# A change to a kernel

A Trainium2 kernel in Tile. Each change is traced through the code before it is run; then its result is given, and at the end why.

## The inputs

From the reference program:

~~~python
D_MODEL = 1024
BATCH = 1
SEQ = 2048
DEPTH = 2
DEC_BATCH = 8
DEC_SEQ = 4
PAST_LEN = 16384
PAGE_SIZE = 128
N_MIXERS = 2
N_ATTN_LAYERS = (DEPTH + 1) // 2
N_LRU_LAYERS = DEPTH // 2
N_HEADS = 8
N_KV_HEADS = 2
HEAD_DIM = D_MODEL // N_HEADS
ATTN_WIDTH = N_HEADS * HEAD_DIM
KV_WIDTH = N_KV_HEADS * HEAD_DIM
N_IDX_HEADS = 16
IDX_DIM = 64
TOPK_MAX = 256
ROPE_THETA = 500000.0
ROT_FRAC = 4
Q_BLOCK = 128
ATTN_SPLITS = (ATTN_WIDTH, KV_WIDTH, KV_WIDTH, N_IDX_HEADS * IDX_DIM, IDX_DIM, N_IDX_HEADS, ATTN_WIDTH)
IN_A = sum(ATTN_SPLITS)
LRU_WIDTH = D_MODEL
N_LRU_BLOCKS = 4
LRU_BLOCK = LRU_WIDTH // N_LRU_BLOCKS
CONV_W = 4
LRU_C = 8.0
EPS = 1e-6
POOL_SLACK = 1.25
kernel_name = "hybrid_dsa_rglru_adaln_step"
F32 = jnp.float32
~~~

The reference program's inputs, by name, type and shape:

~~~text
x_prompt: float32 [1, 2048, 1024]
x_sample: float32 [8, 4, 1024]
cache_k: float32 [1, 1280, 128, 2, 128]
cache_v: float32 [1, 1280, 128, 2, 128]
cache_idx_k: float32 [1, 1280, 128, 64]
state_conv: float32 [1, 8, 3, 1024]
state_h: float32 [1, 8, 1024]
page_table: int32 [8, 128]
c_prompt: float32 [1, 1024]
c_sample: float32 [8, 1024]
norm_g: float32 [2, 1024]
ada_w: float32 [2, 1024, 3072]
ada_b: float32 [2, 3072]
attn_w_in: float32 [1, 1024, 3664]
attn_q_norm: float32 [1, 128]
attn_k_norm: float32 [1, 128]
attn_w_out: float32 [1, 1024, 1024]
lru_w_in: float32 [1, 1024, 2048]
lru_conv_w: float32 [1, 4, 1024]
lru_conv_b: float32 [1, 1024]
lru_w_a: float32 [1, 4, 256, 256]
lru_b_a: float32 [1, 1024]
lru_w_x: float32 [1, 4, 256, 256]
lru_b_x: float32 [1, 1024]
lru_lam: float32 [1, 1024]
lru_w_out: float32 [1, 1024, 1024]
~~~

## The kernel

This version passes the check below. Parts that the changes do not touch are left out, as marked.

~~~python
import math
from contextlib import ExitStack
import numpy as np
import concourse.bass as bass
import concourse.tile as tile
from concourse import mybir
from concourse._compat import with_exitstack
F32 = mybir.dt.float32
F32R = mybir.dt.float32r
BF16 = mybir.dt.bfloat16
I32 = mybir.dt.int32
U32 = mybir.dt.uint32
# ... lines 13 to 15 left out
PSUM = bass.MemoryType.PSUM
DRAM = bass.MemoryType.DRAM
P = 128
D = 1024
S = 2048
NT = S // P
KT = D // P
H = 8
HD = 128
IH = 16
ID = 64
NB = 8
TD = 4
RS = NB * TD
# ... lines 30 to 33 left out
NEG = -1.0e30
# ... lines 35 to 47 left out
def _inv_cdf(p):
    lo, hi = -12.0, 12.0
    for _ in range(200):
# ... lines 51 to 56 left out
def _constants():
    c = {}
    r = np.arange(P)
    c["ident"] = np.eye(P, dtype=np.float32)
    c["causal"] = np.where(r[None, :] <= r[:, None], 0.0, NEG).astype(np.float32)
    z = np.zeros((P, NT), np.float32)
    cf = np.zeros((P, NT), np.float32)
    for t in range(2 * P, S):
# ... lines 65 to 74 left out
    c["s_nm"] = np.where((r[:, None] < 4) & (j4[None, :] < r[:, None]), NEG, 0.0).astype(np.float32)
# ... lines 76 to 89 left out
    for order in (
        ["ident", "causal", "tk_z", "tk_c", "tk_h", "iota9"],
# ... lines 92 to 100 left out
_ROPE_P = np.ascontiguousarray(
    _rope_table(np.arange(S)).reshape(NT, P, 64).transpose(1, 0, 2).reshape(P, NT * 64)
)
_ROPE_S = np.ascontiguousarray(np.tile(_rope_table(PAST + np.arange(TD)), (NB, 1)))
# ... lines 105 to 111 left out
def rope(k, eng, z, nh, d, tab, tmp_pool, rows=P):
# ... lines 113 to 115 left out
    t1 = tmp_pool.tile([P, nh, r], F32, tag=f"rp1_{nh * r}", name="rp1")[:rows]
    t2 = tmp_pool.tile([P, nh, r], F32, tag=f"rp2_{nh * r}", name="rp2")[:rows]
# ... lines 118 to 135 left out
def rstd(k, pool, ss, n, rows, cols, tag):
    ms = pool.tile([P, cols], F32, tag=f"ms_{tag}", name="ms")[:rows]
    rs = pool.tile([P, cols], F32, tag=f"rs_{tag}", name="rs")[:rows]
    k.nc.vector.tensor_scalar(ms, ss, 1.0 / n, EPS, ALU.mult, ALU.add)
    k.nc.gpsimd.tensor_tensor(rs, ms, k.mhalf[:rows, :cols], ALU.pow)
# ... lines 141 to 146 left out
def setup(k, ctx, tc):
# ... lines 148 to 159 left out
    nc.vector.tensor_copy(k.ident_r, k.ident)
# ... lines 161 to 169 left out
def cond_t(k, pool, pps):
# ... lines 171 to 174 left out
    nc.scalar.activation(c, c, AF.Silu, bias=0.0, scale=1.0)
    ps = pps.tile([P, 512], F32, tag="z", name="cps")
    for j in range(KT):
        nc.tensor.transpose(ps[:, j * 16 : j * 16 + 9], c[:, j * P : (j + 1) * P], k.ident[:9, :9])
# ... lines 179 to 182 left out
def ada(k, li, pool, wpool, pps):
# ... lines 184 to 186 left out
    for part, name in ((1, "s"), (0, "b"), (2, "gate")):
        for half in range(2):
# ... lines 189 to 196 left out
            rows = pool.tile([41, 512], F32, tag="mrow", name="mrow")
            nc.vector.tensor_tensor(rows, ps[:41, :], ab, ALU.add)
            if name == "s":
                g = pool.tile([41, 512], F32, tag="grow", name="grow")
                nc.scalar.dma_start(g, dram_ap(k.a["norm_g"], li * D + n0, [[0, 41], [1, 512]]))
                nc.vector.scalar_tensor_tensor(rows, rows, k.one9[:41], g, ALU.add, ALU.mult)
            sl = slice(n0, n0 + 512)
            pb = pps.tile([P, 512], F32, tag="z", name="bps")
            nc.tensor.matmul(pb[:RS], k.s_e9[:41, :], rows, start=True, stop=True)
# ... lines 206 to 209 left out
            nc.tensor.matmul(pb[:1], k.sel0[:41, 0:1], rows, start=True, stop=True)
# ... lines 211 to 213 left out
def make_h(k, x, s, b, pool, pps, tpool, eng):
# ... lines 215 to 217 left out
    nc.scalar.activation(h, x, AF.Square, bias=0.0, scale=1.0, accum_out=ss)
# ... lines 219 to 223 left out
    for c in range(2):
        ps = pps.tile([P, 4, P], F32, tag="tr", name="htr")
        for j in range(4):
            nc.tensor.transpose(ps[:, j, :], h[:, (4 * c + j) * P : (4 * c + j + 1) * P], k.ident)
        split_ps(k, hi[:, 4 * c : 4 * c + 4, :], lo[:, 4 * c : 4 * c + 4, :], ps)
    return hi, lo
def load_w(k, src, row_stride, c0, w, wpool, engs, base=0):
    nc = k.nc
    out = []
    for kk in range(0, KT, 2):
# ... lines 234 to 239 left out
        out.append((hi, lo))
# ... lines 241 to 244 left out
    mm(ps, ah, bh, start=start, stop=False)
    mm(ps, ah, bl, start=False, stop=False)
    mm(ps, al, bh, start=False, stop=stop)
def evac_in(k, gi, i, ps, pool, eng):
# ... lines 249 to 251 left out
    rows = slice(i * P, (i + 1) * P)
    if gi == 0:
# ... lines 254 to 257 left out
        nc.scalar.activation(aw, w, AF.Abs, bias=0.0, scale=1.0 / 32.0)
        sg = k.sg_all[:, i, :]
        nc.vector.tensor_scalar(sg, w, 0.0, 2.0, ALU.is_ge, ALU.mult)
        nc.vector.tensor_scalar(sg, sg, -1.0, None, ALU.add)
        rope(k, eng, z, 1, ID, tab, pool)
        nc.sync.dma_start(k.o["ik_prompt"][rows, :], z[:, 0, :])
        off, n = G0 - a, b - G0
    elif gi in (1, 2):
# ... lines 266 to 272 left out
    elif gi in (3, 4, 5):
# ... lines 274 to 276 left out
        if gi == 3:
            nc.scalar.dma_start(k.o["v_prompt"][rows, :], z[:, 2:4, :].rearrange("p h d -> p (h d)"))
        sq = pool.tile([P, nh, HD], F32, tag="sq", name="sq", bufs=1)
        nc.scalar.activation(sq, z[:, :nh, :], AF.Square, bias=0.0, scale=1.0)
# ... lines 281 to 287 left out
        if gi == 3:
            nc.sync.dma_start(k.o["k_prompt"][rows, :], z[:, :nh, :].rearrange("p h d -> p (h d)"))
# ... lines 290 to 295 left out
    nc.scalar.activation(g[:, :n], ps[:, off : off + n], AF.Silu, bias=0.0, scale=1.0)
    c0 = a + off - G0
    nc.scalar.dma_start(k.g_d[i][:, c0 : c0 + n], g[:, :n])
def sample_h(k, li, x, pool, pps, tag):
    nc = k.nc
    ss = pool.tile([P, 2], F32, tag="sh_ss", name="sh_ss")
    for half in range(2):
        junk = pool.tile([P, 512], F32, tag="u", name="junk")
        nc.scalar.activation(junk[:RS], x[half], AF.Square, bias=0.0, scale=1.0, accum_out=ss[:RS, half : half + 1])
# ... lines 305 to 314 left out
    ps = pps.tile([P, KT, RS], F32, tag="tr", name="shps")
    for j in range(KT):
        nc.tensor.transpose(ps[:, j, :], x[j // 4][:, j % 4 * P : (j % 4 + 1) * P], k.ident[:RS, :RS])
# ... lines 318 to 325 left out
    ps = pst[:RS, :]
# ... lines 327 to 329 left out
    with k.tc.high_priority(offset=AHEAD):
        sample_evac(k, gi, ps, pool)
def sample_evac(k, gi, ps, pool):
# ... lines 333 to 341 left out
    elif gi in (1, 2):
# ... lines 343 to 346 left out
    elif gi in (3, 4, 5):
# ... lines 348 to 353 left out
        nc.scalar.activation(sq, z[:, :nh, :], AF.Square, bias=0.0, scale=1.0)
# ... lines 355 to 371 left out
    nc.scalar.activation(g[:, :n], ps[:, off : off + n], AF.Silu, bias=0.0, scale=1.0)
    c0 = a + off - G0
    nc.sync.dma_start(k.sg_d[:, c0 : c0 + n], g[:, :n])
def sample_scores(k, pool, pps):
    nc = k.nc
    V = nc.vector
# ... lines 378 to 381 left out
    ps = pps.tile([P, 512], F32, tag="st", name="ptps")
    nc.tensor.transpose(ps[:, 0:8], ptf, k.ident[:8, :8])
    V.tensor_copy(k.pages, ps[:, 0:8])
    idx = pool.tile([P, 8, NB], I32, tag="s_idx", name="s_idx", bufs=1)
# ... lines 386 to 391 left out
    for o in range(2):
        for m in range(8):
            c0 = (2 * m + o) * ID
            nc.tensor.transpose(qps[:, o, m, :], qf[:, c0 : c0 + 2 * ID], k.ident[:RS, :RS])
    bd = pool.tile([P, NB, 2, TD, IH], F32, tag="bd", name="bd", bufs=1)
    V.memset(bd, 0.0)
    for par in range(2):
        pr = slice(par * 64, par * 64 + 64)
# ... lines 400 to 408 left out
    V.tensor_tensor(
        wm, k.s_w.unsqueeze(1).to_broadcast([RS, RS, IH]), k.ident[:RS, :RS].unsqueeze(2).to_broadcast([RS, RS, IH]), ALU.mult
    )
    ps = pps.tile([P, 512], F32, tag="st", name="s_wps")
    nc.tensor.matmul(ps, k.ones128[:RS], wm.rearrange("p r h -> p (r h)"), start=True, stop=True)
    wb = pool.tile([P, NB, TD * IH], F32, tag="s_wb", name="s_wb", bufs=1)
    V.tensor_copy(wb.rearrange("p b c -> p (b c)"), ps)
    ps = pps.tile([P, 512], F32, tag="st", name="s_kps")
    nc.tensor.transpose(ps[:ID, 0:RS], k.s_ki[:, 0, :], k.ident[:RS, :RS])
    kn = pool.tile([ID, RS], F32, tag="s_kn", name="s_kn", bufs=1)
    V.tensor_copy(kn, ps[:ID, 0:RS])
    ps = pps.tile([P, 512], F32, tag="sd", name="s_nps")
    for b in range(NB):
# ... lines 422 to 429 left out
    V.tensor_tensor(sn3, sn3, k.s_nm[:TD].unsqueeze(1).to_broadcast([TD, NB, TD]), ALU.add)
    rows = bass.AP(tensor=k.a["cache_idx_k"].tensor, offset=0, ap=[[1024, 1280 * 8], [1, 1024]])
    for b in range(NB):
        for e in range(8):
            raw = pool.tile([P, 1024], F32, tag="s_raw", name="s_raw")
            nc.gpsimd.indirect_dma_start(
                out=raw, out_offset=None, in_=rows, in_offset=bass.IndirectOffsetOnAxis(ap=idx[:, e, b : b + 1], axis=0)
            )
            for g in range(2):
                tp = pps.tile([P, 4, P], F32, tag="st", name="s_tp")
                for j in range(4):
                    nc.tensor.transpose(tp[:, j, :], raw[:, (g * 4 + j) * P : (g * 4 + j + 1) * P], k.ident)
# ... lines 442 to 455 left out
def sample_threshold(k, pool, pps):
    nc = k.nc
    V = nc.vector
    u, cand, m, f, keep = (pool.tile([P, RS], I32, tag=f"st_{x}", name=f"st_{x}", bufs=1) for x in "ucmfk")
    cnt = pool.tile([P, RS], F32, tag="st_cnt", name="st_cnt", bufs=1)
    cn = pool.tile([TD, RS], F32, tag="st_cn", name="st_cn", bufs=1)
    junk = pool.tile([P, P], BF16, tag="st_junk", name="st_junk", bufs=1)
# ... lines 463 to 470 left out
    def total(op, ps):
        V.tensor_tensor(cn, k.SN, fT[:TD], op)
        V.tensor_tensor(cnt[:TD], cnt[:TD], cn, ALU.add)
        nc.tensor.matmul(ps[:, 0:RS], k.ones128, cnt, start=True, stop=True)
        return ps[:, 0:RS]
    def count(op, ps):
        for r in range(RS):
            V.tensor_scalar(junk, k.SC[:, r, :], fT[:, r : r + 1], None, op, ALU.add, accum_out=cnt[:, r : r + 1])
        return total(op, ps)
    def count_top(op, ps):
        V.tensor_tensor(ge, C, fT.unsqueeze(2).to_broadcast([P, RS, 16]), op)
        V.tensor_reduce(cnt, ge, AX.X, ALU.add)
        return total(op, ps)
    def bisect(counter, ps):
        V.memset(u, 0)
        for bit in range(31, -1, -1):
            V.tensor_scalar(cand, u, top if bit == 31 else 1 << bit, None, ALU.bitwise_or)
            to_float(cand)
            V.tensor_scalar(keep, counter(ALU.is_ge, ps), TOPK - 0.5, None, ALU.is_ge)
# ... lines 490 to 494 left out
    ps = pps.tile([P, 512], F32, tag="sd", name="st_ps")
# ... lines 496 to 498 left out
    for hf in range(2):
        V.tensor_tensor(full[:, hf, :], C[:, :, hf * 8 + 7], fT, ALU.is_ge)
# ... lines 501 to 511 left out
    V.tensor_scalar(k.s_need, count(ALU.is_gt, ps4), -1.0, float(TOPK), ALU.mult, ALU.add)
def sample_select(k, pool, pps):
    nc = k.nc
    V = nc.vector
    def t32(name, n=1, dt=F32):
        return pool.tile([P, RS * n], dt, tag=f"ss_{name}", name=f"ss_{name}", bufs=1)
    thr, need = k.sT, k.s_need
    mnew = pool.tile([TD, RS, TD], F32, tag="ss_mnew", name="ss_mnew", bufs=1)
    V.tensor_tensor(
        mnew, k.SN.unsqueeze(2).to_broadcast([TD, RS, TD]), k.ident[:TD, :TD].unsqueeze(1).to_broadcast([TD, RS, TD]), ALU.mult
    )
    new = t32("new", 4)
    ps = pps.tile([P, 512], F32, tag="st", name="ss_nps")
# ... lines 525 to 528 left out
    fl = pool.tile([P, NB], I32, tag="ss_fl", name="ss_fl", bufs=1)
    pc, ph = (pool.tile([P, NB], F32, tag=f"ss_p{x}", name=f"ss_p{x}", bufs=1) for x in "ch")
# ... lines 531 to 536 left out
    for j, x in ((P, ph), (P + 1, pc)):
        V.tensor_copy(R[:, :, j].rearrange("p (b t) -> p b t", t=TD), x.unsqueeze(2).to_broadcast([P, NB, TD]))
# ... lines 539 to 542 left out
    for q in range(4):
        rr = slice(q * HR, (q + 1) * HR)
# ... lines 545 to 547 left out
        V.tensor_tensor(gt, x, bc, ALU.is_gt)
# ... lines 549 to 559 left out
        V.tensor_tensor(rank, rank, need[:, rr].unsqueeze(2).to_broadcast([P, HR, P]), ALU.is_le)
# ... lines 561 to 572 left out
    V.tensor_tensor(ngt3, new3, thr.unsqueeze(2).to_broadcast([P, RS, TD]), ALU.is_gt)
    V.tensor_tensor(neq3, new3, thr.unsqueeze(2).to_broadcast([P, RS, TD]), ALU.is_equal)
    V.tensor_tensor(run, need, teq, ALU.subtract)
    ok = t32("ok")
    for j in range(TD):
        V.scalar_tensor_tensor(ok, run, 0.5, neq3[:, :, j], ALU.is_ge, ALU.mult)
# ... lines 579 to 585 left out
    V.tensor_tensor(ms[:, :RS].rearrange("p (b t) -> p b t", t=TD), npast.rearrange("p (b t) -> p b t", t=TD), rt.to_broadcast([P, NB, TD]), ALU.mult)
    V.tensor_reduce(k.s_np, ms[:, :RS].rearrange("p (b t) -> p b t", t=TD), AX.X, ALU.add)
    V.tensor_scalar(ngt, ngt, -1.0, -NEG, ALU.add, ALU.mult)
    for j in range(TD):
        m4 = ms[:, :RS].rearrange("p (b t) -> p b t", t=TD)
        V.tensor_tensor(m4, ngt3[:, :, j].rearrange("p (b t) -> p b t", t=TD), rt.to_broadcast([P, NB, TD]), ALU.mult)
# ... lines 592 to 594 left out
    for r in range(RS):
        ge = pool.tile([P, 256], F32, tag="ss_ge", name="ss_ge")
        oh = pool.tile([P, 256], BF16, tag="ss_oh", name="ss_oh")
        V.tensor_scalar(ge, k.iota256, base[:, r : r + 1], None, ALU.is_ge)
        V.scalar_tensor_tensor(oh, k.iota256, cum[:, r : r + 1], ge, ALU.is_lt, ALU.mult)
        ps = pps.tile([P, 2, 256], F32, tag="sd", name="ss_ohps")
        for hf in range(2):
            nc.tensor.matmul(ps[:, hf, 0:130], oh[:, hf * P : (hf + 1) * P], R[:, r, :], start=True, stop=True)
        junk = pool.tile([P, P], BF16, tag="ss_junk", name="ss_junk", bufs=1)
        for hf in range(2):
            V.tensor_scalar(junk, ps[:, hf, 0:P], k.s_slot[:, hf : hf + 1], None, ALU.is_le, ALU.add, accum_out=tok[:, hf, r : r + 1])
# ... lines 606 to 610 left out
def sample_attend(k, pool, pps):
    nc = k.nc
    V = nc.vector
    scale = HD ** -0.5
    tr = {}
    for name, src in (("q", k.sq_d), ("g", k.sg_d)):
        ps = pps.tile([P, H, RS], F32, tag="st", name="sa_tp")
        for half in range(2):
            row = pool.tile([P, 512], F32, tag="sa_kT", name="sa_row")[:RS]
            nc.sync.dma_start(row, src[:, half * 512 : half * 512 + 512])
            for h in range(4):
                nc.tensor.transpose(ps[:, half * 4 + h, :], row[:, h * HD : (h + 1) * HD], k.ident[:RS, :RS])
        t = pool.tile([P, H, RS], F32, tag=f"sa_{name}T", name=f"sa_{name}T", bufs=1)
# ... lines 624 to 627 left out
    ps = pps.tile([P, 2, RS], F32, tag="st", name="sa_knp")
    for kv in range(2):
        nc.tensor.transpose(ps[:, kv, :], kn[:, kv, :], k.ident[:RS, :RS])
# ... lines 631 to 636 left out
    for b in range(NB):
        vs = {}
        bt = slice(b * TD, b * TD + TD)
# ... lines 640 to 642 left out
        s_ps = [pps.tile([P, 512], F32, tag="sd", name="sa_s") for _ in range(2)]
# ... lines 644 to 646 left out
        for t in range(TD):
            r = b * TD + t
            ktp = pps.tile([P, 2, 2, P], F32, tag="st", name="sa_ktp")
            for hf in range(2):
# ... lines 651 to 656 left out
                for kv in range(2):
                    nc.tensor.transpose(ktp[:, kv, hf, :], kr[:, kv * HD : (kv + 1) * HD], k.ident)
# ... lines 659 to 666 left out
        mask = pool.tile([P, 256], F32, tag="sa_m", name="sa_m", bufs=1)
        V.tensor_scalar(mask, k.iota256, k.s_np[:, b : b + 1], NEG, ALU.is_ge, ALU.mult)
        mx = pool.tile([P, 2], F32, tag="sa_mx", name="sa_mx")
        sm = pool.tile([P, 2], F32, tag="sa_sm", name="sa_sm")
        for kv in range(2):
            V.tensor_tensor(row[:, kv, 0:256], s_ps[kv][:, 0:256], mask, ALU.add)
            V.tensor_tensor(row[:, kv, 256:260], s_ps[kv][:, 256:260], k.s_new[:, b, :], ALU.add)
        V.tensor_reduce(mx, row, AX.X, ALU.max)
        V.tensor_scalar(mx, mx, -scale, None, ALU.mult)
        for kv in range(2):
            nc.scalar.activation(row[:, kv, :], row[:, kv, :], AF.Exp, bias=mx[:, kv : kv + 1], scale=scale, accum_out=sm[:, kv : kv + 1])
# ... lines 678 to 681 left out
        for kv in range(2):
            for hf in range(2):
                nc.tensor.transpose(pp[:, kv, hf, :], row[:, kv, hf * P : (hf + 1) * P], k.ident)
            nc.tensor.transpose(pn[:TD, kv, :], row[:, kv, 256:260], k.ident)
# ... lines 686 to 704 left out
        for kv in range(2):
            nc.tensor.transpose(ot[:, kv].rearrange("p t h -> p (t h)"), o[:, kv, :], k.ident)
# ... lines 707 to 713 left out
def phase_a(k):
    nc, tc = k.nc, k.tc
    with ExitStack() as es:
        pool = es.enter_context(tc.tile_pool(name="a_w", bufs=2))
        sp = es.enter_context(tc.tile_pool(name="a_s", bufs=1, side="right"))
        k.sT = sp.tile([P, RS], F32, tag="sT", name="sT")
        k.s_need = sp.tile([P, RS], F32, tag="s_need", name="s_need")
        k.pages = sp.tile([P, NB], F32, tag="pages", name="pages")
        k.ones128 = sp.tile([P, P], F32, tag="ones128", name="ones128")
        nc.gpsimd.memset(k.ones128, 1.0)
        k.s_rows = sp.tile([P, 2, RS], I32, tag="s_rows", name="s_rows")
        k.s_np = sp.tile([P, NB], F32, tag="s_np", name="s_np")
        k.s_new = sp.tile([P, NB, TD], F32, tag="s_new", name="s_new")
        k.s_ki = sp.tile([RS, 1, ID], F32, tag="s_ki", name="s_ki")
        k.s_w = sp.tile([RS, IH], F32, tag="s_w", name="s_w")
        wpool = es.enter_context(tc.tile_pool(name="a_wt", bufs=4))
        bc = es.enter_context(tc.tile_pool(name="a_bc", bufs=1))
        pps = es.enter_context(tc.tile_pool(name="a_ps", bufs=2, space=PSUM))
# ... lines 732 to 743 left out
        with tc.tile_pool(name="a_ada", bufs=2) as ap:
# ... lines 745 to 756 left out
        with tc.tile_pool(name="a_sc", bufs=2, side="right") as scp:
# ... lines 758 to 763 left out
        with tc.tile_pool(name="a_st", bufs=2, side="right") as ssp:
            sample_threshold(k, ssp, pps)
        with tc.tile_pool(name="a_ss", bufs=1, side="right") as ssp:
# ... lines 767 to 770 left out
        for hf in range(2):
            hs = []
            if hf == 1:
                with tc.tile_pool(name="a_ada1", bufs=1, side="right") as ap:
                    ada(k, 1, ap, wpool, pps)
                    with tc.tile_pool(name="a_sa", bufs=2, side="right") as ssp:
                        sample_attend(k, ssp, pps)
            for i in range(hf * half, (hf + 1) * half):
                x = pool.tile([P, D], F32, tag="x", name="x")
                nc.sync.dma_start(x, k.a["x_prompt"][i * P : (i + 1) * P, :])
                hs.append(make_h(k, x, s_bc, b_bc, pool, pps, tpool, nc.vector if hf else nc.gpsimd))
            for gi, (a, b) in enumerate(GROUPS):
# ... lines 783 to 785 left out
                for n in range(half):
                    i = hf * half + n
                    ps = pps.tile([P, 512], F32, tag="z", name="zps")
                    for kk in range(KT):
                        hi, lo = hs[n]
# ... lines 791 to 797 left out
def widths(n):
    out = []
    at = 0
    while n - at > 512:
        w = 384 if n - at == 640 else 512
        out.append((at, w))
        at += w
    out.append((at, n - at))
    return out
def prep_keys(k, kt, pool, pd):
    nc = k.nc
    rows = slice(kt * P, (kt + 1) * P)
    kv = pool.tile([P, 2, HD], F32, tag="kload", name="kload")
    nc.sync.dma_start(kv, k.o["k_prompt"][rows, :].rearrange("p (h d) -> p h d", h=2))
    nc.scalar.dma_start(k.v_sb[kt], k.o["v_prompt"][rows, :])
    ik = pool.tile([P, 2, ID], F32, tag="ikload", name="ikload")
    for j in range(2):
        nc.sync.dma_start(ik[:, j, :], k.o["ik_prompt"][rows, :])
    ps = pd.tile([P, 4, P], F32, tag="dots", name="kps")
    for j in range(2):
        nc.tensor.transpose(ps[:, j, :], kv[:, j, :], k.ident)
    nc.tensor.transpose(ps[:, 2, :], ik.rearrange("p a d -> p (a d)"), k.ident)
    kc = slice(kt * P, (kt + 1) * P)
# ... lines 821 to 825 left out
    qi = pool.tile([P, 4, ID], F32, tag="qiload", name="qiload")
    nc.sync.dma_start(qi, k.qi_d[qt][:, hh * 256 : hh * 256 + 256].rearrange("p (h d) -> p h d", d=ID))
    qs = pool.tile([P, 4, 2 * ID], F32R, tag="qis", name="qis")
# ... lines 829 to 831 left out
    ps = pd.tile([P, 4, P], F32, tag="dots", name="qips")
# ... lines 833 to 836 left out
def indexer(k, tiles, scores, pool, spool, pd):
    nc = k.nc
    units = [(qt, c, w) for qt in tiles for c, w in widths((qt + 1) * P)]
    qT, sc = {}, {}
    todo = [(qt, hh) for qt in tiles for hh in range(4)]
# ... lines 842 to 845 left out
    def head(u, h):
        qt, c, w = units[u]
        if qt not in sc:
            sc[qt] = spool.tile([P, S], F32, tag="score", name="score")
            scores.append(sc[qt])
        acc = sc[qt][:, c : c + w]
        q = qT[qt, h // 4][:, h % 4, :]
        ps = pd.tile([P, 512], F32, tag="dots", name="dots")
        nc.tensor.matmul(ps[:, :w], q, k.ki_hi[:, c : c + w], start=True, stop=False)
        nc.tensor.matmul(ps[:, :w], q, k.ki_lo[:, c : c + w], start=False, stop=True)
        eng, tag, bufs = (nc.gpsimd, "relu_g", 2) if h < GP_HEADS else (nc.vector, "relu", 3)
        r = pool.tile([P, 512], F32, tag=tag, name="relu", bufs=bufs)
        nc.scalar.activation(r[:, :w], ps[:, :w], AF.Relu, bias=0.0, scale=1.0)
# ... lines 859 to 870 left out
    for u, (qt, c, w) in enumerate(units):
        for n, h in enumerate(range(GP_HEADS, IH)):
# ... lines 873 to 883 left out
def topk(k, tiles, scores, pool, mpool, spool):
    nc = k.nc
    V = nc.vector
    G = len(tiles)
# ... lines 888 to 891 left out
    for j, qt in enumerate(tiles):
        n = min(512, qt * P)
        V.bn_stats(st[:, j, :], scores[j][:, :n])
# ... lines 895 to 897 left out
    t0, t1 = tiles[0], tiles[-1] + 1
    V.tensor_tensor(sl, sd, k.tk_c[:, t0:t1], ALU.mult)
    cur = pool.tile([P, 2, G], F32, tag="tk_cur", name="tk_cur")
    T, cnt = cur[:, 0, :], cur[:, 1, :]
    V.tensor_tensor(T, sd, k.tk_z[:, t0:t1], ALU.mult)
    V.tensor_tensor(T, T, mv[:, :, 0], ALU.add)
    lo = pool.tile([P, 2, G], F32, tag="tk_lo", name="tk_lo")
    hi = pool.tile([P, 2, G], F32, tag="tk_hi", name="tk_hi")
    V.memset(lo, 0.0)
    V.memset(lo[:, 1, :], 1.0e9)
    V.memset(hi, 0.0)
    V.memset(hi[:, 1, :], -1.0e9)
# ... lines 910 to 921 stand in the diff
        V.copy_predicated(lo, up.to_broadcast([P, 2, G]), cur)
        V.copy_predicated(hi, dn.to_broadcast([P, 2, G]), cur)
        V.scalar_tensor_tensor(tn, cnt, mid, sl, ALU.subtract, ALU.mult)
        V.tensor_tensor(tn, tn, T, ALU.add)
        V.tensor_tensor(den, lo[:, 1, :], hi[:, 1, :], ALU.subtract)
        V.reciprocal(rec, den)
        V.scalar_tensor_tensor(fr, lo[:, 1, :], mid, rec, ALU.subtract, ALU.mult)
        V.tensor_tensor(dh, hi[:, 0, :], lo[:, 0, :], ALU.subtract)
        V.tensor_tensor(fr, fr, dh, ALU.mult)
        V.tensor_tensor(fr, fr, lo[:, 0, :], ALU.add)
        V.tensor_scalar(br[:, 0, :], den, 1.0e8, None, ALU.is_lt)
        V.copy_predicated(tn, br[:, 0, :], fr)
        V.tensor_scalar(e, cnt, mid, None, ALU.subtract)
        V.tensor_tensor(e, e, e, ALU.mult)
# ... lines 936 to 977 stand in the diff
    u, cand, m, f, keep = (pool.tile([P, G], I32, tag=f"tx_{x}", name=f"tx_{x}", bufs=1) for x in "ucmfk")
    cnt = pool.tile([P, G], F32, tag="tx_cnt", name="tx_cnt", bufs=1)
    V.memset(u, 0)
    top = -(1 << 31)
    def to_float(src):
        V.tensor_scalar(m, src, 31, None, ALU.arith_shift_right)
        V.tensor_scalar(m, m, -1, top, ALU.bitwise_xor, ALU.bitwise_or)
        V.tensor_tensor(f, src, m, ALU.bitwise_xor)
    for bit in range(31, -1, -1):
        V.tensor_scalar(cand, u, top if bit == 31 else 1 << bit, None, ALU.bitwise_or)
        to_float(cand)
# ... lines 989 to 1011 stand in the diff
    q = pool.tile([P, 4, HD], F32, tag="qload", name="qload")
    nc.sync.dma_start(q, k.q_d[qt][:, cols].rearrange("p (h d) -> p h d", d=HD))
    u = Ctx()
    u.qt, u.kv, u.mask, u.cols = qt, kv, mask, cols
    u.g = pool.tile([P, 512], F32, tag="gload", name="gload")
    nc.sync.dma_start(u.g, k.g_d[qt][:, cols])
    ps = pps.tile([P, 4, P], F32, tag="t", name="qps")
    for j in range(4):
        nc.tensor.transpose(ps[:, j, :], q[:, j, :], k.ident)
    u.qh = pool.tile([P, 4, P], F32R, tag="qTh", name="qTh")
    u.ql = pool.tile([P, 4, P], F32R, tag="qTl", name="qTl")
    split_ps(k, u.qh, u.ql, ps)
    u.sums = pool.tile([P, 4], F32, tag="sums", name="sums")
    return u
def attend_scores(k, u, j, pool, spool, pqk):
# ... lines 1027 to 1033 stand in the diff
        mm3(k, s[:, :w], (u.qh[:, j, :], u.ql[:, j, :]), (k.kT_hi[:, u.kv, c : c + w], k.kT_lo[:, u.kv, c : c + w]), True, True)
        nm = pool.tile([P, 1], F32, tag="mx", name="mx", bufs=4)
        nc.vector.tensor_tensor_reduce(
            sp[:, c : c + w], s[:, :w], u.mask[:, c : c + w], 1.0, -3.0e38 if mx is None else mx, ALU.add, ALU.max, nm
        )
        mx = nm
    neg = pool.tile([P, 1], F32, tag="neg", name="neg", bufs=4)
    nc.gpsimd.tensor_scalar(neg, mx, -scale, 0.0, ALU.mult, ALU.add)
    nc.scalar.activation(sp[:, :L], sp[:, :L], AF.Exp, bias=neg, scale=scale, accum_out=u.sums[:, j : j + 1])
    return sp
def attend_values(k, u, j, sp, pool, pps, po):
# ... lines 1045 to 1047 left out
    for k0 in range(0, u.qt + 1, 4):
        n = min(4, u.qt + 1 - k0)
        pt_ps = pps.tile([P, 4, P], F32, tag="t", name="pt_ps")
        for i in range(n):
            nc.tensor.transpose(pt_ps[:, i, :], sp[:, (k0 + i) * P : (k0 + i + 1) * P], k.ident)
# ... lines 1053 to 1059 left out
    if j == 3:
# ... lines 1061 to 1063 left out
        for h in range(4):
            c = slice(h * HD, (h + 1) * HD)
            nc.vector.scalar_tensor_tensor(og[:, c], u.o[:, h, :], rs[:, h : h + 1], u.g[:, c], ALU.mult, ALU.mult)
        nc.scalar.dma_start(k.o_d[u.qt][:, u.cols], og)
def phase_b(k):
    nc, tc = k.nc, k.tc
    with ExitStack() as es:
        pool = es.enter_context(tc.tile_pool(name="b_w", reuse_waits="tile", bufs=2))
        kp = es.enter_context(tc.tile_pool(name="b_k", reuse_waits="tile", bufs=1))
        spool = es.enter_context(tc.tile_pool(name="b_s", reuse_waits="tile", bufs=4))
        mpool = es.enter_context(tc.tile_pool(name="b_m", reuse_waits="tile", bufs=4))
        pd = es.enter_context(tc.tile_pool(name="b_pd", reuse_waits="tile", bufs=3, space=PSUM))
        pqk = es.enter_context(tc.tile_pool(name="b_pqk", reuse_waits="tile", bufs=2, space=PSUM))
        pps = es.enter_context(tc.tile_pool(name="b_pt", reuse_waits="tile", bufs=2, space=PSUM))
        po = es.enter_context(tc.tile_pool(name="b_po", reuse_waits="tile", bufs=1, space=PSUM))
        k.kT_hi = kp.tile([P, 2, S], F32R, tag="kT_hi", name="kT_hi")
        k.kT_lo = kp.tile([P, 2, S], F32R, tag="kT_lo", name="kT_lo")
        k.ki_hi = kp.tile([P, S], F32R, tag="ki_hi", name="ki_hi")
        k.ki_lo = kp.tile([P, S], F32R, tag="ki_lo", name="ki_lo")
        k.v_sb = [kp.tile([P, 256], F32, tag=f"v{i}", name=f"v{i}") for i in range(NT)]
        def run(tiles, masks):
            todo = [(qt, kv, mk) for qt, mk in zip(tiles, masks) for kv in range(2)]
            units = [attend_unit(k, *todo[0], pool, pps)]
            last = None
            for n in range(4 * len(todo)):
                u = units[n // 4]
                sp = attend_scores(k, u, n % 4, pool, spool, pqk)
                if n % 4 == 2 and n // 4 + 1 < len(todo):
                    units.append(attend_unit(k, *todo[n // 4 + 1], pool, pps))
                if last:
                    attend_values(k, *last, pool, pps, po)
                last = (u, n % 4, sp)
# ... lines 1096 to 1098 left out
        def merge(*parts):
            at = [[0, n, total] for n, (_, total) in enumerate(parts) if total]
# ... lines 1101 to 1108 left out
        masks = []
        for qt in (0, 1):
            mk = mpool.tile([P, S], BF16, tag="mask", name="mask")
            if qt:
                nc.gpsimd.memset(mk[:, :P], 0.0)
            nc.gpsimd.tensor_copy(mk[:, qt * P : (qt + 1) * P], k.causal)
            masks.append(mk)
        ready = 0
        scores = None
        before = None
# ... lines 1119 to 1125 stand in the diff
                parts.append((run(*before), 8 * sum(t + 1 for t in before[0])))
            old = scores
            if gi + 1 < len(groups):
                for i in range(ready, groups[gi + 1][-1] + 1):
                    prep_keys(k, i, pool, pd)
                ready = max(ready, groups[gi + 1][-1] + 1)
                scores = []
                n = sum(4 * w for t in groups[gi + 1] for _, w in widths((t + 1) * P))
# ... lines 1134 to 1146 stand in the diff
    srcs = [
        (k.a["lru_conv_w"], 0), (k.a["lru_conv_w"], D), (k.a["lru_conv_w"], 2 * D), (k.a["lru_conv_w"], 3 * D),
        (k.a["lru_conv_b"], 0), (k.a["lru_b_a"], 0), (k.a["lru_b_x"], 0), (k.a["lru_lam"], 0),
    ]
    for j, (t, off) in enumerate(srcs):
        nc.sync.dma_start(rows[:, j, :], dram_ap(t, off, [[P, 8], [1, P]]))
    ps = pps.tile([P, 512], F32, tag="t", name="lcps")
    for j in range(8):
        nc.tensor.transpose(ps[:, j * 8 : j * 8 + 8], rows[:, j, :], k.ident[:8, :8])
    cols = k.lp.tile([P, 8, 8], F32, tag="lcols", name="lcols")
    nc.vector.tensor_copy(cols, ps[:, :64].rearrange("p (j f) -> p j f", f=8))
    k.cw = [cols[:, j, :] for j in range(4)]
    k.cb = cols[:, 4, :]
    k.hba = k.lp.tile([P, 8], F32, tag="hba", name="hba")
    k.hbx = k.lp.tile([P, 8], F32, tag="hbx", name="hbx")
    nc.vector.tensor_scalar(k.hba, cols[:, 5, :], 0.5, None, ALU.mult)
    nc.vector.tensor_scalar(k.hbx, cols[:, 6, :], 0.5, None, ALU.mult)
    lam = cols[:, 7, :]
    e = pool.tile([P, 8], F32, tag="lam_e", name="lam_e")
    nc.scalar.activation(e, lam, AF.Abs, bias=0.0, scale=1.0)
    nc.scalar.activation(e, e, AF.Exp, bias=0.0, scale=-1.0)
    den = pool.tile([P, 8], F32, tag="lam_d", name="lam_d")
    nc.vector.tensor_scalar(den, e, 2.0, None, ALU.add)
    nc.vector.reciprocal(den, den)
    y = pool.tile([P, 8], F32, tag="lam_y", name="lam_y")
    nc.vector.tensor_tensor(y, e, den, ALU.mult)
    w = pool.tile([P, 8], F32, tag="lam_w", name="lam_w")
    nc.vector.tensor_tensor(w, y, y, ALU.mult)
    acc = pool.tile([P, 8], F32, tag="lam_a", name="lam_a")
    nc.vector.tensor_scalar(acc, w, 1.0 / 17.0, 1.0 / 15.0, ALU.mult, ALU.add)
    for n in (13, 11, 9, 7, 5, 3, 1):
        nc.vector.tensor_tensor(acc, acc, w, ALU.mult)
        nc.vector.tensor_scalar(acc, acc, 1.0 / n, None, ALU.add)
    nc.vector.tensor_tensor(acc, acc, y, ALU.mult)
    m = pool.tile([P, 8], F32, tag="lam_m", name="lam_m")
    nc.vector.tensor_scalar(m, lam, -1.0, 0.0, ALU.mult, ALU.max)
    nc.vector.tensor_scalar(acc, acc, 4.0, None, ALU.mult)
    k.ql = k.lp.tile([P, 8], F32, tag="ql", name="ql")
    nc.vector.scalar_tensor_tensor(k.ql, m, 2.0, acc, ALU.mult, ALU.add)
# ... lines 1186 to 1190 left out
        for dt, tag, bufs in ((F32, "wraw", 5), (F32R, "whi", 10), (F32R, "wlo", 10))
# ... lines 1192 to 1198 left out
def to_T(k, src, act, n, pps):
    nc = k.nc
    hi, lo = act
    for c in range(2):
        ps = pps.tile([P, 4, P], F32, tag="tr", name="tps")
        for j in range(4):
            nc.tensor.transpose(ps[:, j, :], src[:, (4 * c + j) * P : (4 * c + j + 1) * P], k.ident)
        split_ps(k, hi[:, 4 * c : 4 * c + 4, n * P : (n + 1) * P], lo[:, 4 * c : 4 * c + 4, n * P : (n + 1) * P], ps)
def sample_out(k, li, ps, half, x, y, pool):
    nc = k.nc
    sl = slice(half * 512, half * 512 + 512)
    g = pool.tile([P, 512], F32, tag="u", name="so_g")
# ... lines 1211 to 1219 stand in the diff
    for f in range(KT):
        nc.tensor.transpose(ps[:, f, 0:24], cs[:, f * P : (f + 1) * P], k.ident[:24, :24])
        nc.tensor.transpose(ps[:, f, 24:32], hs[:, f * P : (f + 1) * P], k.ident[:8, :8])
    k.s_old = k.lp.tile([P, KT, NB, 3], F32, tag="s_old", name="s_old")
    nc.vector.tensor_copy(k.s_old, ps[:, :, 0:24].rearrange("p f (b j) -> p f b j", j=3))
    k.s_h0 = k.lp.tile([P, KT, NB], F32, tag="s_h0", name="s_h0")
    nc.vector.tensor_copy(k.s_h0, ps[:, :, 24:32])
def sample_lru(k, nb, ps_in, gemm_gate, pool):
    nc = k.nc
    V = nc.vector
    def t(name, dt=F32):
        return pool.tile([P, 2, RS], dt, tag=f"sl_{name}", name=f"sl_{name}", bufs=1)
    gg, xc, r, i, rc = (t(x) for x in ("gg", "xc", "r", "i", "rc"))
    xh, xl = t("xh", F32R), t("xl", F32R)
    fs = slice(nb * 2, nb * 2 + 2)
    nc.scalar.activation(gg, ps_in[:, 1], AF.Tanh, bias=0.0, scale=0.5)
# ... lines 1236 to 1246 left out
    for j in range(2):
        f = nb * 2 + j
        fc = slice(f, f + 1)
        nc.scalar.activation(r[:, j, :], ps_ri[:, 0, j, :], AF.Tanh, bias=k.hba[:, fc], scale=0.5)
        nc.scalar.activation(i[:, j, :], ps_ri[:, 1, j, :], AF.Tanh, bias=k.hbx[:, fc], scale=0.5)
        nc.scalar.activation(r[:, j, :], r[:, j, :], AF.Tanh, bias=k.ql[:, fc], scale=k.ql[:, fc])
    V.tensor_scalar(rc, r, 1.0, None, ALU.add)
    V.reciprocal(rc, rc)
    nc.scalar.activation(r, r, AF.Sqrt, bias=0.0, scale=1.0)
# ... lines 1256 to 1270 left out
def sample_state_out(k, pool, pps):
# ... lines 1272 to 1274 left out
    for f in range(KT):
        ps = pps.tile([P, 512], F32, tag="z", name="seps")
        ce = pool.tile([P, 24], F32, tag="se_c", name="se_c")
        nc.vector.tensor_copy(ce.rearrange("p (b j) -> p b j", j=3), k.s_xb[:, f, :, 4:7])
        nc.tensor.transpose(ps[:24, 0:P], ce, k.ident)
        nc.tensor.transpose(ps[:NB, P : 2 * P], k.s_h0[:, f, :], k.ident)
        nc.vector.tensor_copy(co[:24, f * P : (f + 1) * P], ps[:24, 0:P])
        nc.vector.tensor_copy(ho[:NB, f * P : (f + 1) * P], ps[:NB, P : 2 * P])
    nc.sync.dma_start(k.o["conv_sample"], co[:24])
    nc.sync.dma_start(k.o["h_sample"], ho[:NB])
def phase_c(k):
    nc, tc = k.nc, k.tc
    V = nc.vector
    with ExitStack() as es:
# ... lines 1289 to 1297 left out
        k.s_xb = one.tile([P, KT, NB, 7], F32, tag="s_xb", name="s_xb")
# ... lines 1299 to 1310 left out
        def row_gemm(act, weight, half, sample):
            ps = [px.tile([P, 512], F32, tag="zo", name="ops") for _ in range(4)]
            pss = pz.tile([P, 512], F32, tag="z", name="sops") if sample else None
            for kk in range(KT):
# ... lines 1315 to 1317 left out
                for n in range(4):
                    sl = slice(n * P, (n + 1) * P)
# ... lines 1320 to 1330 left out
        def out_proj(ch, act):
            tiles = [ch * 4 + n for n in range(4)]
            if ch == 0:
                s_x = [pool.tile([P, 515], F32, tag="xb", name="s_x")[:RS, :512] for _ in range(2)]
                for half in range(2):
                    nc.sync.dma_start(s_x[half], k.a["x_sample"][:, half * 512 : half * 512 + 512])
            x1 = [pool.tile([P, D], F32, tag="row", name="x1", bufs=4) for _ in tiles]
            for half in range(2):
                sl = slice(half * 512, half * 512 + 512)
                ps, pss = row_gemm(act, k.a["attn_w_out"], half, k.ogT if ch == 0 else None)
                with tc.high_priority(offset=AHEAD):
                    for n, i in enumerate(tiles):
# ... lines 1343 to 1353 left out
        def norm(ch, act, x1):
            for n, x in enumerate(x1):
                nc.scalar.dma_start(k.x1_d[ch * 4 + n], x)
                junk = pool.tile([P, D], BF16, tag="junk", name="junk", bufs=1)
                ss = pool.tile([P, 1], F32, tag="ss", name="ss")
                nc.scalar.activation(junk, x, AF.Square, bias=0.0, scale=1.0, accum_out=ss)
# ... lines 1360 to 1363 left out
        def lru(ch, nb, hT, uT):
            sample = ch == 0
            sps = px.tile([P, 2, 2, 2, RS], F32, tag="zo", name="sps") if sample else None
            def columns(part):
                ps = [pz.tile([P, 512], F32, tag="z", name="zps") for _ in range(2)]
# ... lines 1369 to 1381 left out
            for j, ps in enumerate(columns(0)):
# ... lines 1383 to 1388 left out
                nc.scalar.activation(xc, xb[:, 3:515], AF.Identity, bias=k.cb[:, f : f + 1], scale=k.cw[3][:, f : f + 1])
# ... lines 1390 to 1395 left out
                xcs.append((xc, xh, xl))
            for ps in columns(1):
                th = pool.tile([P, 512], F32, tag="th", name="thg")
                nc.scalar.activation(th, ps, AF.Tanh, bias=0.0, scale=0.5)
                g = pool.tile([P, 512], F32, tag="gg", name="gg", bufs=2)
                V.scalar_tensor_tensor(g, th, 1.0, ps, ALU.add, ALU.mult)
                gs.append(g)
            if nb == 3 and ch + 1 < NC:
                nxt.append(load_o(ch + 1))
            wg = [
                load_split(k, wpool, dram_ap(k.a[n], nb * 65536, [[256, P], [P * 256, 2], [1, 256]]), q)
                for q, n in enumerate(("lru_w_a", "lru_w_x"))
# ... lines 1408 to 1416 left out
            for j in range(2):
                f = nb * 2 + j
                fc = slice(f, f + 1)
                th = []
                for q, hb in ((0, k.hba), (1, k.hbx)):
# ... lines 1422 to 1424 left out
                    nc.scalar.activation(t, ps, AF.Tanh, bias=hb[:, fc], scale=0.5)
                    th.append(t)
                xc = xcs[j][0]
                u = pool.tile([P, 512], F32, tag="u", name="u")
                nc.scalar.activation(u, th[0], AF.Tanh, bias=k.ql[:, fc], scale=k.ql[:, fc])
# ... lines 1430 to 1432 left out
                nc.scalar.activation(u, u, AF.Sqrt, bias=0.0, scale=1.0)
# ... lines 1434 to 1445 left out
        def lru_out(ch, half, uT):
            sl = slice(half * 512, half * 512 + 512)
# ... lines 1448 to 1462 left out
        NC = S // 512
# ... lines 1464 to 1481 left out
        ps = ptr.tile([P, 4, P], F32, tag="tr", name="endps")
        for r in range(3):
            nc.tensor.transpose(ps[:8, r, :], tail[:, :, r], k.ident)
        nc.tensor.transpose(ps[:8, 3, :], hst, k.ident)
# ... lines 1486 to 1500 left out
_INS = [
    "x_prompt", "x_sample", "cache_k", "cache_v", "cache_idx_k", "state_conv", "state_h", "page_table",
# ... lines 1503 to 1505 left out
_SHAPES = {
    "x_prompt": (S, D), "x_sample": (RS, D), "c_prompt": (1, D), "c_sample": (NB, D),
    "cache_k": (1280 * 128, 256), "cache_v": (1280 * 128, 256), "cache_idx_k": (1280 * 128, 64),
}
_OUTS = [
    ("y_prompt", (S, D), (1, S, D)), ("y_sample", (RS, D), (NB, TD, D)),
    ("k_prompt", (S, 256), (1, 1, S, 2, HD)), ("v_prompt", (S, 256), (1, 1, S, 2, HD)),
    ("ik_prompt", (S, ID), (1, 1, S, ID)),
    ("k_sample", (RS, 256), (1, NB, TD, 2, HD)), ("v_sample", (RS, 256), (1, NB, TD, 2, HD)),
    ("ik_sample", (RS, ID), (1, NB, TD, ID)),
    ("conv_prompt", (3, D), (1, 1, 3, D)), ("h_prompt", (1, D), (1, 1, D)),
    ("conv_sample", (NB * 3, D), (1, NB, 3, D)), ("h_sample", (NB, D), (1, NB, D)),
]
def kernel(**inputs):
# ... lines 1520 to 1531 left out
    for name, shape, _ in _OUTS:
# ... lines 1533 to 1536 left out
    return tuple(r.results[0][f"out_{name}"].reshape(shape) for name, _, shape in _OUTS)
~~~

## The check

Each version is built for the chip and then run in the instruction-level simulator with its race detector on. The run must end, and the outputs must be finite and agree with the reference within bounds. A version can fail by a data race, a semaphore race, a deadlock, NaN or inf, wrong values, a read of memory that it has not written, or a refusal by the build. The simulator fills memory that was never written with NaN and refuses most reads of bytes that still belong to an earlier tile. Tile gives a tile its slot at its first write; tiles of one tag take their slots in the order in which the code first writes them, while other ready work may be reordered; a deadlock over slots is found when the kernel is built.

## Change 1, to the kernel above

~~~diff
--- before.py
+++ after.py
@@ -910,12 +910,12 @@
     mid = TOPK - 3.5
     up, dn, br, bad = (pool.tile([P, 1, G], I32, tag=f"tk_{x}", name=f"tk_{x}") for x in ("up", "dn", "br", "bad"))
     den, rec, fr, dh, tn, e = (small(x) for x in ("den", "rec", "fr", "dh", "tn", "e"))
-    junk = pool.tile([P, S], BF16, tag="tk_junk", name="tk_junk", bufs=1)
+    masks = [mpool.tile([P, S], BF16, tag="mask", name="mask") for _ in tiles]
     sgn = small("sgn")
     for _ in range(TK_ROUNDS - 1):
         for j, qt in enumerate(tiles):
             L = (qt + 1) * P
-            nc.scalar.activation(junk[:, :L], scores[j][:, :L], AF.Sign, bias=T[:, j : j + 1], scale=-1.0, accum_out=sgn[:, j : j + 1])
+            nc.scalar.activation(masks[j][:, :L], scores[j][:, :L], AF.Sign, bias=T[:, j : j + 1], scale=-1.0, accum_out=sgn[:, j : j + 1])
         V.scalar_tensor_tensor(cnt, sgn, -0.5, k.tk_h[:, t0:t1], ALU.mult, ALU.add)
         V.tensor_scalar(up[:, 0, :], cnt, mid, None, ALU.is_ge)
         V.tensor_scalar(dn[:, 0, :], cnt, mid, None, ALU.is_lt)
@@ -936,42 +936,45 @@
         V.tensor_scalar(bad[:, 0, :], e, 14.0, None, ALU.is_gt)
         V.copy_predicated(T, bad[:, 0, :], tn)
     r, r1, tf, tx, ok = (small(x) for x in ("r", "r1", "tf", "tx", "ok"))
-    masks = []
     for j, qt in enumerate(tiles):
         L = (qt + 1) * P
-        y = spool.tile([P, S], F32, tag="tk_y", name="tk_y", bufs=1)
-        V.tensor_scalar(junk[:, :L], scores[j][:, :L], T[:, j : j + 1], None, ALU.is_ge, ALU.add, accum_out=cnt[:, j : j + 1])
-        V.scalar_tensor_tensor(y[:, :L], junk[:, :L], NEG, scores[j][:, :L], ALU.mult, ALU.add)
+        mk = masks[j][:, :L]
+        V.tensor_scalar(mk, scores[j][:, :L], T[:, j : j + 1], None, ALU.is_ge, ALU.add, accum_out=cnt[:, j : j + 1])
         rj, r1j = r[:, j : j + 1], r1[:, j : j + 1]
         V.tensor_scalar(rj, cnt[:, j : j + 1], -1.0, float(TOPK), ALU.mult, ALU.add)
         V.tensor_scalar(r1j, rj, 1.0, None, ALU.add)
         m9 = pool.tile([P, 9], F32, tag="tk_m9", name="tk_m9")
         V.tensor_copy(m9[:, 0:1], T[:, j : j + 1])
-        V.max(m9[:, 1:9], y[:, :L])
+        m16 = pool.tile([P, 2, 8], F32, tag="tk_m16", name="tk_m16")
+        for n, c in enumerate(range(0, L, S // 2)):
+            c = slice(c, min(L, c + S // 2))
+            y = spool.tile([P, S // 2], F32, tag="tk_y", name="tk_y", bufs=1)[:, : c.stop - c.start]
+            V.scalar_tensor_tensor(y, mk[:, c], NEG, scores[j][:, c], ALU.mult, ALU.add)
+            V.max(m9[:, 1:9] if L <= S // 2 else m16[:, n, :], y)
+        if L > S // 2:
+            V.max(m9[:, 1:9], m16.rearrange("p a b -> p (a b)"))
         pick = pool.tile([P, 9], F32, tag="tk_pick", name="tk_pick")
         V.scalar_tensor_tensor(pick, k.iota9, rj, m9, ALU.is_equal, ALU.mult, accum_out=tf[:, j : j + 1])
         V.scalar_tensor_tensor(pick, k.iota9, r1j, m9, ALU.is_equal, ALU.mult, accum_out=tx[:, j : j + 1])
-        mk = mpool.tile([P, S], BF16, tag="mask", name="mask")
-        V.tensor_scalar(mk[:, :L], scores[j][:, :L], tf[:, j : j + 1], NEG, ALU.is_lt, ALU.mult)
-        masks.append(mk)
+        V.tensor_scalar(mk, scores[j][:, :L], tf[:, j : j + 1], NEG, ALU.is_lt, ALU.mult)
     V.tensor_tensor(ok, tx, tf, ALU.is_lt)
     V.scalar_tensor_tensor(ok, r, 0.0, ok, ALU.is_ge, ALU.mult)
     V.scalar_tensor_tensor(ok, r, 7.0, ok, ALU.is_le, ALU.mult)
     nbad = small("nbad", w=1)
     V.tensor_reduce(nbad, ok, AX.X, ALU.add)
     V.tensor_scalar(nbad, nbad, -1.0, float(G), ALU.mult, ALU.add)
-    return masks, (nbad, junk, y)
-def topk_check(k, tiles, scores, masks, state, pool, pqk):
-    nc = k.nc
-    nbad, junk, y = state
+    return masks, nbad
+def topk_check(k, tiles, scores, masks, nbad, pool, spool, pqk):
+    nc = k.nc
     ps = pqk.tile([P, 512], F32, tag="s", name="flagps")
     nc.tensor.matmul(ps[0:1, 0:1], nbad, k.ones, start=True, stop=True)
     flag = pool.tile([1, 1], I32, tag="tk_flag", name="tk_flag")
     nc.vector.tensor_copy(flag, ps[0:1, 0:1])
     rv = nc.values_load(flag[0:1, 0:1], engines=[mybir.EngineType.DVE], min_val=0, max_val=P * len(tiles))
+    tmp = spool.tile([P, S // 2], F32, tag="tk_y", name="tk_y", bufs=1)
     with k.tc.If(rv > 0):
-        topk_exact(k, tiles, scores, masks, pool, junk, y)
-def topk_exact(k, tiles, scores, masks, pool, junk, tmp):
+        topk_exact(k, tiles, scores, masks, pool, tmp)
+def topk_exact(k, tiles, scores, masks, pool, tmp):
     nc = k.nc
     V = nc.vector
     G = len(tiles)
@@ -989,23 +992,28 @@
         for j, qt in enumerate(tiles):
             L = (qt + 1) * P
             V.tensor_scalar(
-                junk[:, :L], scores[j][:, :L], f.bitcast(F32)[:, j : j + 1], None, ALU.is_ge, ALU.add, accum_out=cnt[:, j : j + 1]
+                masks[j][:, :L], scores[j][:, :L], f.bitcast(F32)[:, j : j + 1], None, ALU.is_ge, ALU.add, accum_out=cnt[:, j : j + 1]
             )
         V.tensor_scalar(keep, cnt, TOPK - 0.5, None, ALU.is_ge)
         V.copy_predicated(u, keep, cand)
     to_float(u)
     T = f.bitcast(F32)
+    carry = pool.tile([P, 1], F32, tag="tx_carry", name="tx_carry", bufs=1)
     need = pool.tile([P, G], F32, tag="tx_need", name="tx_need", bufs=1)
     for j, qt in enumerate(tiles):
         L = (qt + 1) * P
         x, mk, t = scores[j][:, :L], masks[j][:, :L], T[:, j : j + 1]
-        V.tensor_scalar(junk[:, :L], x, t, None, ALU.is_gt, ALU.add, accum_out=cnt[:, j : j + 1])
+        V.tensor_scalar(mk, x, t, None, ALU.is_gt, ALU.add, accum_out=cnt[:, j : j + 1])
         V.tensor_scalar(need[:, j : j + 1], cnt[:, j : j + 1], -1.0, float(TOPK), ALU.mult, ALU.add)
         V.tensor_scalar(mk, x, t, None, ALU.is_equal)
-        V.tensor_tensor_scan(tmp[:, :L], mk, mk, 0.0, ALU.add, ALU.bypass)
-        V.scalar_tensor_tensor(tmp[:, :L], tmp[:, :L], need[:, j : j + 1], mk, ALU.is_le, ALU.mult)
-        V.scalar_tensor_tensor(tmp[:, :L], x, t, tmp[:, :L], ALU.is_gt, ALU.add)
-        V.tensor_scalar(mk, tmp[:, :L], -1.0, -NEG, ALU.add, ALU.mult)
+        for c in range(0, L, S // 2):
+            c = slice(c, min(L, c + S // 2))
+            y = tmp[:, : c.stop - c.start]
+            V.tensor_tensor_scan(y, mk[:, c], mk[:, c], carry if c.start else 0.0, ALU.add, ALU.bypass)
+            V.tensor_copy(carry, y[:, -1:])
+            V.scalar_tensor_tensor(y, y, need[:, j : j + 1], mk[:, c], ALU.is_le, ALU.mult)
+            V.scalar_tensor_tensor(y, x[:, c], t, y, ALU.is_gt, ALU.add)
+            V.tensor_scalar(mk[:, c], y, -1.0, -NEG, ALU.add, ALU.mult)
 def attend_unit(k, qt, kv, mask, pool, pps):
     nc = k.nc
     cols = slice(kv * 512, kv * 512 + 512)
@@ -1027,7 +1035,7 @@
     nc = k.nc
     L = (u.qt + 1) * P
     scale = HD ** -0.5
-    sp = spool.tile([P, S], F32, tag="sp", name="sp", bufs=2)
+    sp = spool.tile([P, S], F32, tag="sp", name="sp", bufs=3)
     mx = None
     for c, w in widths(L):
         s = pqk.tile([P, 512], F32, tag="s", name="s")
@@ -1119,7 +1127,7 @@
         now = (groups[0], masks)
         for gi, tiles in enumerate(groups):
             if gi:
-                masks, state = topk(k, tiles, scores, pool, mpool, spool)
+                masks, nbad = topk(k, tiles, scores, pool, mpool, spool)
                 now = (tiles, masks)
             parts = []
             if before:
@@ -1134,13 +1142,12 @@
                 parts.append((indexer(k, groups[gi + 1], scores, pool, spool, pd), n))
             merge(*parts)
             if gi:
-                topk_check(k, tiles, old, masks, state, pool, pqk)
+                topk_check(k, tiles, old, masks, nbad, pool, spool, pqk)
+            if gi == 3:
+                rows = [spool.tile([P, S // 2], F32, tag="tk_y", name="lrows", bufs=1) for _ in range(3)]
+                lru_consts(k, rows[0][:8].rearrange("p (a b) -> p a b", a=8), pool, pps)
+                sample_lru_state(k, rows[1][: NB * 3], rows[2][:NB], pps)
             before = now
-            if gi == 3:
-                y = spool.tile([P, S], F32, tag="tk_y", name="lrows", bufs=1)
-                lru_consts(k, y[:8, :D].rearrange("p (a b) -> p a b", a=8), pool, pps)
-                y = spool.tile([P, S], F32, tag="tk_y", name="lrows", bufs=1)
-                sample_lru_state(k, y[: NB * 3].rearrange("p (a b) -> p a b", a=2), pps)
         merge((run(*before), 1))
 def lru_consts(k, rows, pool, pps):
     nc = k.nc
@@ -1211,9 +1218,8 @@
     nc.sync.dma_start(g[:RS], k.s_ada[li, "gate"][:, sl])
     nc.vector.tensor_tensor(g[:RS], ps[:RS, :], g[:RS], ALU.mult)
     nc.vector.tensor_tensor(y, g[:RS], x, ALU.add)
-def sample_lru_state(k, rows, pps):
-    nc = k.nc
-    cs, hs = rows[:, 0, :], rows[:NB, 1, :]
+def sample_lru_state(k, cs, hs, pps):
+    nc = k.nc
     nc.sync.dma_start(cs, k.a["state_conv"])
     nc.sync.dma_start(hs, k.a["state_h"])
     ps = pps.tile([P, 512], F32, tag="t", name="slps")[:, : KT * 32].rearrange("p (f c) -> p f c", f=KT)
~~~

### Trace

1. The hunks in order.
- topk: `junk` [P,2048] BF16 goes. `masks` are now declared first, tag "mask" in `mpool` (bufs 4), and serve as the Sign output.
- topk, second part: `y` shrinks to [P,1024] and is chunked, with new `m16` [P,2,8]. `mk` is the `is_ge` scratch and then the mask. The state is `nbad` alone.
- topk_check: `tmp` [P,1024] of tag "tk_y" is declared before the `If`.
- topk_exact: masks act as scratch for the counts; the scan is chunked with `carry` [P,1].
- attend_scores: "sp" bufs go from 2 to 3.
- phase_b: signatures change. At `gi == 3` three tiles of tag "tk_y", bufs=1, replace two sequential ones of double width.
- sample_lru_state: `cs` and `hs` arrive as two tiles instead of two halves of one.

2. Masks as Sign output: are the bytes and slots sound? ScalarE writes BF16 to SBUF, as it did into `junk`. Only `accum_out=sgn` is used from it. The first write of a mask moves to the start of topk. At group gi the live masks are those of `before` (gi-1), still to be read by `run(*before)`, plus the new ones. Masks of gi-2 were read in the merge of gi-1, already written in the code. The declaration point is in the same function as before, so the count of live masks is unchanged. The group list is left out, but the initial group has two masks, and 2+2 fits four slots. No read of a new mask waits on a later holder.

3. Mask values through topk. `V.tensor_scalar(mk, ..., is_ge, ALU.add, accum_out=cnt)` gives 0/1, exact in BF16. Then `y = mk*NEG + score` per chunk, and only after all chunks does the `is_lt` line overwrite `mk`. The chunk reads come first in the code, and Tile orders read against write.

4. Chunk arithmetic. L=384: range(0,384,1024) gives one chunk of 384, and max writes `m9[:,1:9]`. L=1024: one chunk, same branch, since `L <= S // 2`. L=1152: chunks 1024 and 128, into m16[:,0] and m16[:,1]. L=2048: 1024 and 1024. Both halves of m16 are written before `V.max(m9[:, 1:9], m16...)`. The top 8 of the two top-8 lists is the top 8 of all. The narrowest chunk, 128, has more than 8 elements. The values agree with the earlier single max.

5. `y` slots in topk: the second `y` is first written after the first chunk's max. The accessors of the first `y` are the STT and the max, neither depending on the second. With one slot this chain moves forward. The last `y` is no longer carried to topk_check, so its release does not hang on the `If`.

6. `tmp` in topk_check: first written inside the `If`, by the scan. Is it read unwritten? `y = tmp[:, ...]` is written by `V.tensor_tensor_scan(y, ...)` over the exact chunk, then read. Its slot predecessor is the last topk `y`, whose readers are finished without it. The next holder, `rows[0]`, comes after the `If`. How the builder places a slot first written inside an `If` is not stated by the Trainium skill; nothing in the printed lines makes it circular.

7. The scan carry. The first chunk starts at 0.0 and `carry` is written from `y[:, -1:]` before the second chunk's scan reads it. It is copied before `y` is overwritten by the `is_le` line. For L=1152 the second chunk reads `mk[:,1024:1152]`, still the equality mask, because the last line changes only chunk one. The carry is an fp32 [P,1] scalar, and every operand starts in partition 0, so the quadrant hazard does not arise. The counts are at most 2048, exact in fp32.

8. Space per partition: `tk_y` 8192 to 4096, `junk` minus 4096, "sp" plus 8192; m16 adds 2*64 and carry 4 before padding. Net growth is small, and the total cannot be formed from the printed lines.

9. The LRU rows. `rows = [spool.tile([P, S // 2], ..., tag="tk_y", bufs=1) for _ in range(3)]`. Rows[0] is written by eight DMAs in lru_consts, read by eight transposes, and then free. The view `[:8]` as [8,8,128] covers 1024 columns, which fits. Rows[1] takes the slot at `nc.sync.dma_start(cs, ...)`. Next `nc.sync.dma_start(hs, ...)` is the first write of rows[2], same tag, one slot. It must wait until rows[1] is released, which depends on all accessors of `cs`.

10. Who accesses `cs`? The loop has f=0: transpose `cs[:, 0:128]` into ps[:,0,0:24], then transpose `hs[:, 0:128]` into ps[:,0,24:32]. f=1: `cs[:,128:256]`, then `hs`. f=7: `cs[:,896:1024]`, then `hs`. So release of rows[1] needs the cs transpose of f=7. In the code's order that stands behind the hs transposes of f=0 to 6. The hs transpose of f=0 reads bytes that the hs DMA writes, and that DMA needs rows[1]'s slot.

11. Could the cs transposes be pulled ahead of the hs ones? Their columns in `ps` are disjoint, and ready work may be reordered, so data alone would permit cs f=0..7, release, hs DMA, hs f=0..7. But all sixteen write one PSUM tile: KT*32 = 256 fp32 is 1 KiB, one bank. Tile tracks PSUM by bank and keeps two TensorE instructions on one bank in queue order. If that order is an edge for the scheduler, the cs transpose of f=1 stays behind the hs transpose of f=0. The cycle is: hs DMA -> release of rows[1] -> cs transpose f=1 -> hs transpose f=0 -> hs DMA. The earlier code held both in one tile, `rows[:, 0, :]` and `rows[:NB, 1, :]`, and had no such cycle.

12. Remaining places: "sp" with three buffers only loosens a wait. The `before = now` move does not alter what lru_consts sees. topk_exact's counts write masks before their final value is built, and `run` of those masks is traced in a later iteration or, for the last group, after the loop.

13. Weighing: the values in topk and in the exact path hold, and operands are legal. The fault met first is the pair `cs` and `hs` alive at once in the single slot of "tk_y", with interleaved transposes into one bank. It would be found while building, as a slot deadlock. The remaining doubt is whether the scheduler may reorder same-bank transposes, which would let it through. The forecast is a deadlock.

Verdict before the run: it deadlocks (chance of passing: 21 in 100).

### Result

The version deadlocked.

~~~text
DeadlockException: Deadlock detected!
Tile lrows_18343 (needed by I-18400, InstDMACopy from kernel.py::1224) is waiting for a slot of tag 'tk_y' of pool 'b_s' (bufs=1); all of that tag's slots are held by lrows_18342.
Tile qis_21754 (needed by I-21755, InstTensorScalarPtr from kernel.py::829) is waiting for a slot of tag 'qis' (without tag= or offset=, a tile's tag is its name) of pool 'b_w' (bufs=2); all of that tag's slots are held by qis_21675, qis_21711.
Tile qiload_23321 (needed by I-23322, InstDMACopy from kernel.py::827) is waiting for a slot of tag 'qiload' (without tag= or offset=, a tile's tag is its name) of pool 'b_w' (bufs=2); all of that tag's slots are held by qiload_21752, qiload_23309.
Tile qload_22111 (needed by I-22112, InstDMACopy from kernel.py::1021) is waiting for a slot of tag 'qload' (without tag= or offset=, a tile's tag is its name) of pool 'b_w' (bufs=2); all of that tag's slots are held by qload_21174, qload_21598.
Tile gload_21600 (needed by I-21601, InstDMACopy from kernel.py::1025) is waiting for a slot of tag 'gload' (without tag= or offset=, a tile's tag is its name) of pool 'b_w' (bufs=2); all of that tag's slots are held by gload_20888, gload_21176.
Tile score_20988 (needed by I-20994, InstTensorScalarPtr from kernel.py::861) is waiting for a slot of tag 'score' (without tag= or offset=, a tile's tag is its name) of pool 'b_s' (bufs=4); all of that tag's slots are held by score_16561, score_17126, score_18679, score_19346.
Tile relu_21011 (needed by I-21012, InstActivation from kernel.py::858) is waiting for a slot of tag 'relu_g' of pool 'b_w' (bufs=2); all of that tag's slots are held by relu_20992, relu_20998.
Tile relu_21029 (needed by I-21030, InstActivation from kernel.py::858) is waiting for a slot of tag 'relu' (without tag= or offset=, a tile's tag is its name) of pool 'b_w' (bufs=3); all of that tag's slots are held by relu_21005, relu_21017, relu_21023.
[cut]
~~~

## Trying a fix

Steps 9 to 11 found it: line 1224 is the `hs` DMA, I-18400; lrows_18343 is rows[2], and lrows_18342, rows[1], holds the one `tk_y` slot. This repair finishes every `cs` transpose before anything needs `hs`; a second slot would return saved space. The message is cut.

~~~diff
--- before.py
+++ after.py
@@ -1222,8 +1222,9 @@
     nc = k.nc
     nc.sync.dma_start(cs, k.a["state_conv"])
-    nc.sync.dma_start(hs, k.a["state_h"])
     ps = pps.tile([P, 512], F32, tag="t", name="slps")[:, : KT * 32].rearrange("p (f c) -> p f c", f=KT)
     for f in range(KT):
         nc.tensor.transpose(ps[:, f, 0:24], cs[:, f * P : (f + 1) * P], k.ident[:24, :24])
+    nc.sync.dma_start(hs, k.a["state_h"])
+    for f in range(KT):
         nc.tensor.transpose(ps[:, f, 24:32], hs[:, f * P : (f + 1) * P], k.ident[:8, :8])
     k.s_old = k.lp.tile([P, KT, NB, 3], F32, tag="s_old", name="s_old")
~~~

All eight `cs` transposes now precede the `hs` DMA, so rows[1] can be released without anything that reads rows[2]. Slots and space stay as they were, and both loops fill the same disjoint columns of `ps` before the two copies. The other listed waits are probably consequences. The remaining risk is a fault hidden behind the deadlock, such as `tmp` first written inside the `If`; a pass is likely. Chance of passing: 85 in 100.

The patched version passed the check.

The build, which now completes, confirms the cause, and the simulator's check passes; the patched version was not run on a chip. The patch cures the fault and keeps the whole change, with the one slot of 1024 columns. The change's two tiles in the single slot, not the patch, give up the overlap of the two loads that the original double-width tile allowed: the `hs` load has to wait for eight `cs` transposes. No printed line shows another place to mend. That the other waits were consequences is borne out, since the build completes.

## Why change 1 failed

With one slot, the next tile's first write waits for every access to the tile before it, so no such access may stand in queue order behind a reader of the next tile. Tile's release rule and TensorE's queue order together decide the case. Before the change, both loads went into one tile of 2048 columns, so neither waited for the other's release.

On a chip. The build stops while the instructions are being ordered, so no program exists and nothing reaches a chip.

The trace in hindsight. The forecast was right, and by the real cause. Steps 9 to 11 decided it, and their numbers recount: KT*32 = 256 fp32, 1 KiB, one bank; sixteen transposes. Step 11 left open whether same-bank transposes could be reordered; the build stopped with `cs` transposes still outstanding, and passed once the two loops stood apart with the `hs` DMA between them, which bears out that their order is kept. Step 6 names `rows[0]` as the next holder after `tmp`, which is so only at `gi == 3`; after the other checks that a further group follows, it is the next `y` of `topk`. Step 2 rested on the left-out group list, step 8 on a space total that cannot be formed, and step 6 on how the builder places a slot first written inside an `If`; the patched version keeps that `tmp` and passes. No second fault showed.

To carry over. When tiles share a tag, as after a split of one tile, count the tiles whose uses interleave against `bufs`: with one slot, no access to the first tile may wait, by data or by queue order, on anything that needs the second.
